# A change to a kernel

A Trainium2 kernel in Tile for eight cores. Each change is traced through the code before it is run; then its result is given, and at the end why.

## The inputs

From the reference program:

~~~python
D_MODEL = 1024
BATCH = 1
SEQ = 256
DEPTH = 2
CHUNK = 64
Q_BLOCK = 128
EPS = 1e-6
NEG_INF = -1e30
GM_WIDTH = 512
GM_GROUPS = 4
GM_CH = GM_WIDTH // GM_GROUPS
GM_SPAN = 128
MLA_HEADS = 4
MLA_Q_RANK = 256
MLA_KV_RANK = 128
MLA_NOPE = 128
MLA_ROPE = 64
MLA_V = 128
ROPE_THETA = 10000.0
DIFF_HEADS = 4
DIFF_HEAD = 64
DIFF_V = 2 * DIFF_HEAD
REL_BUCKETS = 32
REL_MAX_DIST = 128
N_BRANCH = 3
BRANCH_WIDTH = 512
FFN_DENSE = 2816
N_EXPERTS = 8
TOP_K = 2
FFN_EXPERT = 3584
N_DENSE = (DEPTH + 1) // 2
N_MOE = DEPTH // 2
A_COLS = 2 * GM_WIDTH
C_Q_COLS = DIFF_HEADS * 2 * DIFF_HEAD
C_K_COLS = DIFF_HEADS * 2 * DIFF_HEAD
C_V_COLS = DIFF_HEADS * DIFF_V
IN_SIZES = (A_COLS, MLA_Q_RANK, MLA_KV_RANK, MLA_ROPE, C_Q_COLS, C_K_COLS, C_V_COLS)
IN_SPLITS = tuple(int(v) for v in np.cumsum(IN_SIZES)[:-1])
IN_WIDTH = int(sum(IN_SIZES))
kernel_name = 'hybrid_gmlp_mla_diffattn_moe_encoder'
~~~

The reference program's inputs, by name, type and shape, before any split over the cores:

~~~text
x: bfloat16 [1, 256, 1024]
g_mix: bfloat16 [2, 1024]
w_in: bfloat16 [2, 1024, 3008]
gm_ln_g: bfloat16 [2, 512]
gm_ln_b: bfloat16 [2, 512]
gm_w_s: bfloat16 [2, 4, 128, 128]
gm_b_s: bfloat16 [2, 4, 128]
mla_g_cq: bfloat16 [2, 256]
mla_g_ckv: bfloat16 [2, 128]
mla_w_uq: bfloat16 [2, 256, 768]
mla_w_ukv: bfloat16 [2, 128, 1024]
diff_lq1: bfloat16 [2, 64]
diff_lk1: bfloat16 [2, 64]
diff_lq2: bfloat16 [2, 64]
diff_lk2: bfloat16 [2, 64]
diff_g_sub: bfloat16 [2, 128]
rel_bias: bfloat16 [32, 4]
w_gate: bfloat16 [2, 3, 1024, 1024]
b_gate: bfloat16 [2, 3, 1024]
w_branch: bfloat16 [2, 3, 512, 1024]
w_o: bfloat16 [2, 1024, 1024]
g_ffn: bfloat16 [2, 1024]
ffn_w1: bfloat16 [1, 1024, 2816]
ffn_w3: bfloat16 [1, 1024, 2816]
ffn_w2: bfloat16 [1, 2816, 1024]
moe_router: bfloat16 [1, 1024, 8]
moe_w1: bfloat16 [1, 8, 1024, 3584]
moe_w3: bfloat16 [1, 8, 1024, 3584]
moe_w2: bfloat16 [1, 8, 3584, 1024]
g_final: bfloat16 [1024]
~~~

## The kernel

This version passes the check below. Parts that the changes do not touch are left out, as marked.

~~~python
import math
from contextlib import ExitStack
import ml_dtypes
import numpy as np
import concourse.bass as bass
from concourse import mybir
BF = mybir.dt.bfloat16
FH = mybir.dt.float16
F32 = mybir.dt.float32
ALU = mybir.AluOpType
ACTF = mybir.ActivationFunctionType
AX = mybir.AxisListType
ALL = ("core_a", "core_b", "hbm")
HEAD = ("core_a", "core_b")
EPS = 1e-6
NRING = 13
DEPTH = 4
def input_shard_spec():
    return {
        "mla_w_uq": (None, None, HEAD),
        "mla_w_ukv": (None, None, HEAD),
        "gm_w_s": (None, HEAD, None, None),
# ... lines 23 to 30 left out
        "ffn_w3": (None, None, ALL),
        "ffn_w2": (None, ALL, None),
        "moe_w1": (None, ALL, None, None),
        "moe_w3": (None, ALL, None, None),
        "moe_w2": (None, ALL, None, None),
    }
def _consts():
    bf = ml_dtypes.bfloat16
    i = np.arange(128)
    ident = np.eye(128)
    tri = (i[:, None] < i[None, :]).astype(np.float32)
    cm = (i[:, None] // 64 <= i[None, :] // 64).astype(np.float32)
    iota = np.broadcast_to(i[None, :], (128, 128)).astype(np.float32)
    c128 = np.concatenate([ident, tri, cm, iota], 1).astype(bf)
    t = np.arange(256)
    msk = np.where(t[None, :] // 64 <= t[:, None] // 64, 0.0, -1e30).astype(bf)
    rel = np.arange(-255, 256)
    nb, me = 16, 8
    ret = np.where(rel > 0, nb, 0)
    n = np.abs(rel)
    nf = np.maximum(n, 1).astype(np.float32)
    large = me + (np.log(nf / np.float32(me)) / np.float32(math.log(128 / me)) * np.float32(nb - me)).astype(np.int32)
    large = np.minimum(large, nb - 1)
    buck = ret + np.where(n < me, n, large)
    oh = np.zeros((2, 32, 512), np.float32)
    for qb in range(2):
        j = np.arange(383)
        oh[qb][buck[j + 255 - 127 - 128 * qb], j] = 8.0
    oh = oh.reshape(64, 512).astype(bf)
    pos = np.arange(256, dtype=np.float32)
    inv = np.float32(10000.0) ** (-np.arange(0, 64, 2, dtype=np.float32) / np.float32(64))
    ang = pos[:, None] * inv[None, :]
    cos, sin = np.cos(ang).T, np.sin(ang).T
    cosT = np.concatenate([cos, cos], 0)
    sinT = np.concatenate([-sin, sin], 0)
    ropek = np.concatenate([cosT, sinT], 1).astype(np.float16)
    cs = np.concatenate([cosT, sinT], 0)
    ropeq = np.concatenate([cs[:, :128], cs[:, 128:]], 0).astype(np.float16)
    sel = np.zeros((8, 130), np.float32)
    sel[4:6, 0:128] = 1.0 / 128
    sel[0:4, 128] = 1.0 / 256
    sel[4:6, 129] = 1.0 / 128
    return c128, msk, oh, ropek, ropeq, sel
def kernel(tc, ins, outs):
    nc = tc.nc
    V, S, T, G = nc.vector, nc.scalar, nc.tensor, nc.gpsimd
# ... lines 77 to 80 left out
    qoff = qb * 128
    c128_np, msk_np, oh_np, ropek_np, ropeq_np, sel_np = _consts()
    c128_d = nc.inline_tensor(c128_np, name="c128_d")
    msk_d = nc.inline_tensor(msk_np, name="msk_d")
    oh_d = nc.inline_tensor(oh_np, name="oh_d")
    ropek_d = nc.inline_tensor(ropek_np, name="ropek_d")
    ropeq_d = nc.inline_tensor(ropeq_np, name="ropeq_d")
    sel_d = nc.inline_tensor(sel_np, name="sel_d")
    scr_d = nc.dram_tensor("scr_d", [128 * 512 + 512], F32)
    es = ExitStack()
    sb = es.enter_context(tc.sbuf_pool(name="sb", bufs=1))
    ring = es.enter_context(tc.sbuf_pool(name="ring", bufs=NRING))
    pp = es.enter_context(tc.psum_pool(name="pp", bufs=6))
    py = es.enter_context(tc.psum_pool(name="py", bufs=1))
    wk = es.enter_context(tc.sbuf_pool(name="wk", bufs=8))
    def t_(shape, name, dt=FH, tag=None):
        return sb.tile(shape, dt, name=name, tag=tag or name)
    def w_(shape, name, dt=F32):
        n = int(np.prod(shape[1:]))
        big = n * (4 if dt == F32 else 2) > 512
        full = wk.tile([128, 256], F32 if big else FH, name=name, tag="k1" if big else "k5")
        v = full[0:shape[0], :]
        if big and dt != F32:
            v = v.bitcast(dt)
        if not big and dt == F32:
            v = v.bitcast(F32)
        v = v[:, 0:n]
        if len(shape) == 3:
            v = v.rearrange("p (a b) -> p a b", a=shape[1])
        return v
    def slot(name):
        return ring.tile([128, 4096], BF, name=name, tag="r")
    cnt = [0]
    def ps(dt=F32, n=512):
        cnt[0] += 1
        return pp.tile([128, n], dt, name=f"ps{cnt[0]}", tag="p")
    xtok = t_([128, 2, 1024], "xtok", BF, tag="bigA")
    x2d = ins["x"][0]
    xtr = xtok[:]
    nc.sync.dma_start(out=xtok[:, 0, :], in_=x2d[0:128, :])
    nc.scalar.dma_start(out=xtok[:, 1, :], in_=x2d[128:256, :])
    c128 = t_([128, 4, 128], "c128", BF)
    nc.scalar.dma_start(out=c128[:], in_=c128_d[:, :].rearrange("p (a f) -> p a f", a=4))
    ident, tri, cmk, iota = c128[:, 0, :], c128[:, 1, :], c128[:, 2, :], c128[:, 3, :]
    gmr = t_([128, 8], "gmr", BF)
    nc.scalar.dma_start(out=gmr[:], in_=ins["g_mix"][0].rearrange("(p k) -> p k", k=8))
    sel_c = t_([8, 130], "sel_c", F32)
    nc.gpsimd.dma_start(out=sel_c[:], in_=sel_d[:, :])
    vrows = t_([64, 128], "vrows", BF)
    V.memset(vrows[:], 1.0)
    R_CQ, R_CKV, R_GF, R_GM1, R_BG, R_LNG, R_LNB, R_SUB = 0, 8, 12, 14, 15, 21, 23, 25
    SYN = mybir.DependencyInfo(mybir.DependencyClass.Sync, mybir.DependencyReason.DATA)
    order = []
    def big(o, i):
        d = nc.sync.dma_start(out=o, in_=i)
        if len(order) >= DEPTH:
            tc.add_manual_dep(d.ins, order[-DEPTH].ins.name, SYN, reason="pace")
        order.append(d)
        return d
    def vrow(r, n, src, w=128):
        nc.gpsimd.dma_start(out=vrows[r:r + n, 0:w], in_=src)
    Wl = {}
    def load_win(l):
        wlu = t_([128, 8, 128], f"wlu{l}", BF, tag="wlu")
        w = slot(f"win{l}")[:, 0:3584].rearrange("p (k f) -> p k f", k=8)
        Wl["wlu", l], Wl["win", l] = wlu, w
        src = ins["w_in"][l].rearrange("(p k) f -> p k f", k=8)
        c7 = (pid + 1) // 8
        def ld(o, off, n):
            big(o, src[:, :, bass.ds(off, n)])
# ... lines 151 to 157 left out
    def load_mid(l):
# ... lines 159 to 163 left out
        wb = sl[:, 1024:2048].rearrange("p (n k f) -> p n k f", n=2, k=4)
        c = t_([128, 128], f"wsp{l}", BF, tag="wsp")
        d = t_([64, 128], f"bsb{l}", BF, tag="bsb")
        Wl["wuq", l], Wl["wukv", l], Wl["wsp", l], Wl["bsb", l] = a, b, c, d
        Wl["wa", l], Wl["wb", l] = wa, wb
# ... lines 169 to 174 left out
    def dup_mid(l):
        sl, a = Wl["slm", l], Wl["wuq", l]
        G.tensor_copy(a[0:64, :, 192:224], a[0:64, :, 160:192])
        G.tensor_copy(a[0:64, :, 224:256], a[0:64, :, 128:160])
        G.tensor_copy(sl[64:128, 2048:3584], sl[0:64, 2048:3584])
    def dup_a(l):
        sl = Wl["slm", l]
        G.tensor_copy(sl[64:128, 0:1024], sl[0:64, 0:1024])
    def load_b(l):
# ... lines 184 to 196 left out
        for h in range(2):
            big(wo[:, h * 4:h * 4 + 4, :], wos[:, h * 4:h * 4 + 4, :])
    chunks = {}
    fw = {}
    def load_ffn13():
        for nm in ("ffn_w1", "ffn_w3"):
            fw[nm] = slot(nm)[:, 0:2816].rearrange("p (k f) -> p k f", k=8)
        for h in range(0, 8, 2):
            for nm in ("ffn_w1", "ffn_w3"):
                src = ins[nm][0].rearrange("(p k) f -> p k f", k=8)
                big(fw[nm][:, h:h + 2, :], src[:, h:h + 2, :])
    def load_ffn2():
        w = slot("ffn_w2")[:, 0:3072].rearrange("p (k f) -> p k f", k=3)
        fw["ffn_w2"] = w
        for m in range(2):
            big(w[:, m, :], ins["ffn_w2"][0, m * 128:m * 128 + 128])
        big(w[0:96, 2, :], ins["ffn_w2"][0, 256:352, :])
    def q_chunk(j):
        def f13(nm):
            def f():
                w = slot(f"{nm}_{j}")[:].rearrange("p (k f) -> p k f", k=8)
                chunks[nm, j] = w
                src = ins["moe_" + nm][0, 0, :, j * 512:(j + 1) * 512].rearrange("(k p) f -> p k f", p=128)
                for h in range(0, 8, 2):
                    big(w[:, h:h + 2, :], src[:, h:h + 2, :])
            return f
        def f2():
            w = slot(f"w2_{j}")[:].rearrange("p (k f) -> p k f", k=4)
            chunks["w2", j] = w
            src = ins["moe_w2"][0, 0, j * 512:(j + 1) * 512, :].rearrange("(k p) f -> p k f", p=128)
            for h in range(4):
                big(w[:, h:h + 1, :], src[:, h:h + 1, :])
        return [f13("w1"), f13("w3"), f2]
    pend = [load_ffn13, load_ffn2, lambda: load_win(1), lambda: load_mid(1), lambda: load_b(1)]
    for j in range(7):
        pend += q_chunk(j)
    def pump(n):
        for _ in range(n):
            if pend:
                pend.pop(0)()
# ... lines 237 to 258 left out
    latL = t_([128, 8, 256], "latL")
    gsL = t_([128, 8, 4], "gsL", F32)
    aL = t_([128, 8, 256], "aL")
    bL = t_([128, 8, 2, 128], "bL")
    cL = t_([128, 8, 128], "cL")
    mL = t_([128, 8, 256], "mL")
    m2L = t_([128, 8, 256], "m2L")
# ... lines 266 to 269 left out
    NS = 32
    semi = [0]
    with tc.collective(replica_groups=[list(range(8))], shared_outs=[b[:] for b in (xgL, stL, latL, gsL, aL, bL, cL, mL, m2L, ffL, fsL, stL2, lsL)], sems=NS) as cc:
        def send(dst, src, pat="R p f -> S p R f", kind="repeat", **kw):
            s = cc.sems[semi[0]]
            semi[0] += 1
            inc = cc.remote_dma_broadcast_einops(dst, src, remote_sem=s, **{kind: pat}, **kw)
            return s, inc, dst
        def send_pk(dst, src):
            return send(dst, src, "R (j k) f -> S (R j) k f", sizes={"k": 8})
        def send_row(dst, src):
            return send(dst, src, "R p f -> S (R p) f")
        def recv(h):
            cc.wait_inc(h[0], h[1], acquire=[h[2]])
        ms = ExitStack()
        ms.enter_context(tc.manual_schedule())
        S.preload_act_table_set("natural_log_exp_and_others")
        onesb = t_([128, 128], "onesb")
# ... lines 288 to 295 left out
        identh = t_([128, 128], "identh")
        gm0 = t_([128, 8], "gm0", F32)
        V.tensor_copy(gm0[:], gmr[:])
        def rstd(o, i, n):
            p = int(o.shape[0])
            S.activation(o, i, ACTF.Ln, scale=1.0 / n, bias=epst[0:p, :])
            return S.activation(o, o, ACTF.Exp, scale=-0.5)
        def row_stats(dst, x32, name):
            sq = w_([128, 256], name + "q", BF)
            S.activation(sq, x32, ACTF.Square)
            p = ps()
            T.matmul(p[0:1, 0:256], lhsT=onesb[:, 0:1], rhs=sq, start=True, stop=True)
            st = t_([1, 256], name + "s", F32)
            V.tensor_copy(st[:], p[0:1, 0:256])
            return send_row(dst, st[:])
        def rows_r(land, name):
            p = ps()
            T.matmul(p[:, 0:256], lhsT=onesf[0:8, :], rhs=land, start=True, stop=True)
            rb = t_([128, 256], f"rB{name}", F32, tag="rB")
            rstd(rb[:], p[:, 0:256], 1024)
            return rb
        def rows_rt(land, name):
            p = ps()
            for b in range(2):
                T.matmul(p[:, b:b + 1], lhsT=land[:, b * 128:(b + 1) * 128], rhs=onesf[0:8, 0:1], start=True, stop=True)
            rt = t_([128, 2], f"rt{name}", F32, tag="rt")
            rstd(rt[:], p[:, 0:2], 1024)
            return rt
        def sigm(o, x, o2=None):
            S.activation(x, x, ACTF.Exp, scale=-1.0)
            S.activation(x, x, ACTF.Ln, bias=1.0)
            S.activation(o, x, ACTF.Exp, scale=-1.0)
        def gelu_a(x, tmp):
            V.tensor_tensor(tmp, x, x, ALU.mult)
            V.tensor_scalar(tmp, tmp, 0.044715 * 1.5957691216057308, 1.5957691216057308, ALU.mult, ALU.add)
            V.tensor_tensor(tmp, tmp, x, ALU.mult)
            V.tensor_scalar(tmp, tmp, -40.0, None, ALU.max)
            sigm(tmp, tmp)
# ... lines 334 to 361 left out
        def vc(r, n=128):
            return vec[0:n, r:r + 1]
# ... lines 364 to 371 left out
        def prep_bias():
            rbs = t_([32, 128], "rbs", BF)
            V.tensor_copy(rbs[:], rbh[:, bass.ds(hd, 1)].to_broadcast([32, 128]))
            p = ps()
            T.matmul(p[:, 0:512], lhsT=rbs[:], rhs=oh[:], start=True, stop=True)
            tb = t_([128, 512], "tb", F32, tag="j2b")
            S.activation(tb[:], p[:, 0:512], ACTF.Copy)
            nc.gpsimd.dma_start(out=scr_d[0:128 * 512].rearrange("(p f) -> p f", f=512), in_=tb[:])
            bm = t_([128, 256], "bm", F32)
            Wl["bm"] = bm
            nc.gpsimd.dma_start(out=bm[:], in_=scr_d[127:127 + 128 * 511].rearrange("(p f) -> p f", f=511)[:, 0:256])
        def prep_lam():
            lp = w_([128, 4, 64], "lp", F32).rearrange("p (m l) f -> p m l f", m=2)
            ls = t_([128, 2, 2], "ls", F32)
            for m in range(2):
                V.tensor_tensor(lp[:, m], lt[:, 2 * m], lt[:, 2 * m + 1], ALU.mult)
            V.tensor_reduce(ls[:], lp, AX.X, ALU.add)
            S.activation(ls[:], ls[:], ACTF.Exp)
            V.tensor_tensor(nlam[:], ls[:, 1], ls[:, 0], ALU.subtract)
            for l in range(2):
                li = 0.8 - 0.6 * math.exp(-0.3 * l)
                V.tensor_scalar(nlam[:, l:l + 1], nlam[:, l:l + 1], -li, None, ALU.add)
                V.tensor_scalar(gsub[:, l:l + 1], vc(R_SUB + l), 1.0 - li, None, ALU.mult)
        WT, Bc = {}, {}
        def prep_mid(l):
            p = ps(BF, 1024)
            T.transpose(p[:, 0:128], Wl["wsp", l][:], ident)
            wt = t_([128, 128], f"wt{l}", BF, tag="wt")
            V.tensor_tensor(wt[:], p[:, 0:128], cmk, ALU.mult)
            p2 = ps()
            T.matmul(p2[0:64, 0:128], lhsT=onesb[:, 0:64], rhs=wt[:], start=True, stop=True)
            bc = t_([64, 128], f"bc{l}", F32, tag="bc")
            bh = w_([64, 128], f"bh{l}", F32)
            S.activation(bh, Wl["bsb", l][:], ACTF.Copy)
            V.scalar_tensor_tensor(bc[:], p2[0:64, 0:128], lbh[:, l:l + 1], bh, ALU.mult, ALU.add)
            WT[l], Bc[l] = wt, bc
        rB = t_([128, 256], "rB0", F32, tag="rB")
        dg = w_([128, 2, 128], "dg0", F32)
        for b in range(2):
            V.tensor_scalar(dg[:, b, :], identf[:], r_tok[:, b:b + 1], None, ALU.mult)
        V.tensor_copy(identh[:], ident)
        def load_small2():
            for i, nm in enumerate(("diff_lq1", "diff_lk1", "diff_lq2", "diff_lk2")):
                nc.gpsimd.dma_start(out=lt[:, i], in_=ins[nm][:, :].unsqueeze(0).to_broadcast([128, 2, 64]))
            nc.gpsimd.dma_start(out=ropek[:], in_=ropek_d[:, :])
            nc.gpsimd.dma_start(out=ropeq[:], in_=ropeq_d[bass.ds(qoff, 128), :])
            nc.gpsimd.dma_start(out=router[:], in_=ins["moe_router"][0, bass.ds(pid * 128, 128), :])
            nc.gpsimd.dma_start(out=gfin[:], in_=ins["g_final"][bass.ds(pid * 128, 128)].unsqueeze(0).to_broadcast([128, 128]))
        for l in range(2):
            win, wlu = Wl["win", l], Wl["wlu", l]
            xs_ = [xT] if l else [xT, xTl]
            def proj(o, wk_, sl_=slice(0, 256), srcs=None):
                srcs = srcs or xs_
                n = len(srcs) * 8
                i = 0
                for x_ in srcs:
                    for k in range(8):
                        T.matmul(o, lhsT=wk_(k), rhs=x_[:, k, sl_], start=(i == 0), stop=(i == n - 1))
                        i += 1
            if l == 1:
                recv(hS)
                rB = rows_r(fsL[:], "1")
                r_tok = rows_rt(fsL[:], "1")
                recv(hX)
            plu = ps()
            pl, pu = plu[:, 0:256], None
            if l == 0:
                proj(plu[:, 0:256], lambda k: wlu[:, k, :])
                prb = ps()
                T.matmul(prb[:, 0:256], lhsT=onesf[:], rhs=dg.rearrange("p b f -> p (b f)"), start=True, stop=True)
                S.activation(rB[:], prb[:, 0:256], ACTF.Copy)
            else:
                for k in range(8):
                    T.matmul(plu[:, 0:256], lhsT=wlu[:, k, :], rhs=xT[:, k, :], start=(k == 0), stop=False)
            pv = ps()
            pvv = pv[:, 0:384].rearrange("p (b f) -> p b f", b=2)
            def proj_v():
                for b in range(2):
                    n = len(xs_) * 8
                    i = 0
                    for x_ in xs_:
                        for k in range(8):
                            T.matmul(pvv[:, b, :], lhsT=x_[:, k, b * 128:(b + 1) * 128], rhs=win[:, k, 256:448], start=(i == 0), stop=(i == n - 1))
                            i += 1
            if l == 1:
                proj_v()
                recv(hXl)
                for k in range(8):
                    T.matmul(plu[:, 0:256], lhsT=wlu[:, k, :], rhs=m2L[:, k, :], start=False, stop=(k == 7))
            lf = w_([64, 256], f"lf{l}", F32)
            V.tensor_tensor(lf, plu[0:64, 0:256], rB[0:64, :], ALU.mult)
            gl = glat[:, l, bass.ds(pid, 1)]
            lat = t_([128, 256], f"lat{l}")
            S.activation(lat[0:64, :], lf, ACTF.Copy, scale=gl)
            hE0 = send(latL[0:64], lat[0:64, :])
            V.scalar_tensor_tensor(lat[64:128, :], lf, gl, lat[0:64, :], ALU.mult, ALU.subtract)
            hE1 = send(latL[64:128], lat[64:128, :])
            lsq = w_([64, 256], f"lsq{l}", BF)
            S.activation(lsq, lf, ACTF.Square)
            pq2 = ps()
            T.matmul(pq2[0:1, 0:256], lhsT=onesb[0:64, 0:1], rhs=lsq, start=True, stop=True)
            lss = t_([1, 256], f"lss{l}", F32)
            S.activation(lss[:], pq2[0:1, 0:256], ACTF.Copy)
            hLS = send_row(lsL[:], lss[:])
            ur = t_([64, 256], f"ur{l}", F32, tag="ur")
            V.tensor_tensor(ur[:], plu[64:128, 0:256], rB[64:128, :], ALU.mult)
            if l == 0:
                proj_v()
                load_mid(0)
                prep_bias()
                load_b(0)
                load_small2()
                dup_mid(0)
                pump(8)
            pdq = ps()
            proj(pdq[:, 0:128], lambda k: win[:, k, 0:128], bass.ds(qoff, 128))
            pdk = ps()
            proj(pdk[:, 0:256], lambda k: win[:, k, 128:256])
            gx = w_([128, 2, 64], f"gx{l}", F32)
            V.tensor_tensor(gx, pvv[:, :, 0:64], r_tok[:].unsqueeze(2).to_broadcast([128, 2, 64]), ALU.mult)
            dv = t_([128, 2, 128], f"dv{l}", tag="dv")
            for b in range(2):
                S.activation(dv[:, b, :], pvv[:, b, 64:192], ACTF.Copy, scale=r_tok[:, b:b + 1])
            dq = w_([128, 128], f"dq{l}", FH)
            V.tensor_tensor(dq, pdq[:, 0:128], rB[:, bass.ds(qoff, 128)], ALU.mult)
            gt = w_([128, 2, 64], f"gt{l}", F32)
            gelu_a(gx, gt)
            dk = w_([128, 256], f"dk{l}", FH)
            V.tensor_tensor(dk, pdk[:, 0:256], rB[:], ALU.mult)
            if l == 0:
                V.tensor_tensor(BM8[:], Wl["bm"][:], msk[:], ALU.add)
            mx = t_([128, 2], f"mx{l}", F32, tag="mx")
            spv = []
            for m in range(2):
                sp = ps()
                spv.append(sp)
                T.matmul(sp[:, 0:256], lhsT=dq[m * 64:(m + 1) * 64, :], rhs=dk[m * 64:(m + 1) * 64, :], start=True, stop=False)
                T.matmul(sp[:, 0:256], lhsT=ident, rhs=BM8[:], start=False, stop=True)
            for m in range(2):
                V.tensor_reduce(mx[:, m:m + 1], spv[m][:, 0:256], AX.X, ALU.max)
            V.tensor_scalar(mx[:], mx[:], -0.125, None, ALU.mult)
            gv = t_([128, 2, 64], f"gv{l}", F32, tag="gv")
            V.tensor_tensor(gv[:], gt, gx, ALU.mult)
            P = w_([128, 2, 256], f"P{l}", FH)
# ... lines 516 to 526 left out
            V.tensor_tensor(lsum[:, 1:2], lsum[:, 1:2], nlam[:, l:l + 1], ALU.mult)
            aw = w_([128, 256], f"aw{l}", FH)
            aw2 = w_([128, 256], f"aw2{l}", FH)
            V.tensor_scalar(aw2, P[:, 0, :], lsum[:, 0:1], None, ALU.mult)
            V.scalar_tensor_tensor(aw, P[:, 1, :], lsum[:, 1:2], aw2, ALU.mult, ALU.add)
# ... lines 532 to 534 left out
            def gate_mm(n):
                p = ps()
                gps[n] = p
                proj(p[:, 0:256], lambda k: wg[:, n * 8 + k, :])
            def gate_post(n):
                gp = w_([128, 256], f"gp{l}{n}", F32)
                V.tensor_tensor(gp, gps[n][:, 0:256], rB[:], ALU.mult)
                V.tensor_scalar(gp, gp, hbg[:, l * 3 + n:l * 3 + n + 1], -40.0, ALU.add, ALU.max)
                tt = t_([128, 256], f"tg{l}{n}", F32, tag=f"tg{n}")
                sigm(tt[:], gp)
                tg[n] = tt
            tp = ps(FH, 1024)
            for b in range(2):
                T.transpose(tp[:, b * 128:(b + 1) * 128], aw[:, b * 128:(b + 1) * 128], identh[:])
            aT = w_([128, 256], f"aT{l}", FH)
            V.tensor_copy(aT, tp[:, 0:256])
            po = ps()
            for b in range(2):
                T.matmul(po[:, 0:128], lhsT=dv[:, b, :], rhs=aT[:, b * 128:(b + 1) * 128], start=(b == 0), stop=(b == 1))
            sq = w_([128, 128], f"sq{l}", BF)
            S.activation(sq, po[:, 0:128], ACTF.Square)
            pn = ps()
            T.matmul(pn[:, 0:128], lhsT=onesb[:], rhs=sq, start=True, stop=True)
            recv(hE0)
            recv(hE1)
            wuq, wukv = Wl["wuq", l], Wl["wukv", l]
            k1 = w_([64, 256], f"k1{l}", FH)
            k2 = w_([64, 256], f"k2{l}", FH)
            V.tensor_tensor(k1, latL[0:64, 6, :], ropek[:, 0:256], ALU.mult)
            V.tensor_tensor(k2, latL[0:64, 7, :], ropek[:, 256:512], ALU.mult)
            kr = w_([128, 256], f"kr{l}", FH)
            V.tensor_tensor(kr[0:64, :], k1, k2, ALU.add)
            V.tensor_tensor(kr[64:128, :], k1, k2, ALU.add)
            pq = ps()
            for k in range(4):
                T.matmul(pq[:, 0:128], lhsT=wuq[:, k, 0:128], rhs=latL[:, k, bass.ds(qoff, 128)], start=(k == 0), stop=(k == 3))
            for k in range(4):
                T.matmul(pq[:, 128:256], lhsT=wuq[:, k, 128:256], rhs=latL[:, k, bass.ds(qoff, 128)], start=(k == 0), stop=(k == 3))
# ... lines 573 to 628 left out
            for b in range(2):
                T.transpose(tp[:, b * 128:(b + 1) * 128], Pn[:, b * 128:(b + 1) * 128], identh[:])
            g2 = t_([128, 2], f"g2{l}", F32, tag="g2")
            V.tensor_tensor(g2[:], gr[:, 0:2], gr[:, 0:2], ALU.mult)
            mT = w_([128, 256], f"mT{l}", FH)
            V.tensor_copy(mT, tp[:, 0:256])
            V.tensor_tensor(g2[:], gr[:, 2:4], g2[:], ALU.subtract)
# ... lines 636 to 641 left out
            bS = t_([128, 2, 128], f"bS{l}")
            S.activation(bS[:, 0, :], po[:, 0:128], ACTF.Copy)
            V.tensor_tensor(bS[:, 1, :], po[:, 0:128], bS[:, 0, :], ALU.subtract)
            hB = send(bL[:].rearrange("p r a f -> p r (a f)"), bS[:].rearrange("p a f -> p (a f)"))
            vf = w_([128, 2, 64], f"vf{l}", F32)
            vh = w_([128, 4, 64], f"vh{l}", FH)
            for b in range(2):
                V.tensor_scalar(vf[:, b, :], gv[:, b, :], gr[:, b:b + 1], g2[:, b:b + 1], ALU.subtract, ALU.mult)
            S.activation(vh[:, 0:2, :], vf, ACTF.Copy)
            V.tensor_tensor(vh[:, 2:4, :], vf, vh[:, 0:2, :], ALU.subtract)
            ut = t_([64, 256], f"ut{l}", F32, tag="ut")
# ... lines 653 to 665 left out
            aS = t_([128, 256], f"aS{l}")
            S.activation(aS[0:64, :], am, ACTF.Copy)
            V.tensor_tensor(aS[64:128, :], am, aS[0:64, :], ALU.subtract)
            hA = send(aL[:], aS[:])
            gate_post(1)
            gate_post(0)
            if l == 0:
                tpx = ps()
                for b in range(2):
                    T.matmul(tpx[:, b * 128:(b + 1) * 128], lhsT=xtok[:, b, bass.ds(pid * 128, 128)], rhs=ident, start=True, stop=True)
                V.tensor_copy(xo[:], tpx[:, 0:256])
            recv(hC)
            pc = ps()
            for h in range(4):
                T.matmul(pc[:, 0:256], lhsT=wb[:, 1, h, :], rhs=cL[:, 2 * h:2 * h + 2, :].rearrange("p r f -> p (r f)"), start=(h == 0), stop=(h == 3))
            mc = w_([128, 256], f"mc{l}", F32)
            V.tensor_tensor(mc, tg[2][:], pc[:, 0:256], ALU.mult)
            recv(hB)
            pb = ps()
            for i in range(8):
                h, hl = i % 4, i // 4
                T.matmul(pb[:, 0:256].rearrange("p (r f) -> p r f", r=2), lhsT=wb[:, 0, h, :], rhs=bL[:, 2 * h:2 * h + 2, hl, :], start=(i == 0), stop=(i == 7))
            mb = w_([128, 256], f"mb{l}", F32)
            V.tensor_tensor(mb, tg[1][:], pb[:, 0:256], ALU.mult)
            V.tensor_tensor(mc, mc, mb, ALU.add)
            recv(hA)
            pa = ps()
            for r in range(8):
                T.matmul(pa[:, 0:256], lhsT=wa[:, r, :], rhs=aL[:, r, :], start=(r == 0), stop=(r == 7))
            mb2 = w_([128, 256], f"mb2{l}", F32)
            V.tensor_tensor(mb2, tg[0][:], pa[:, 0:256], ALU.mult)
            mS = t_([128, 256], f"mS{l}")
            if l == 0:
                V.tensor_tensor(mc, mc, mb2, ALU.add)
                S.activation(mS[:], mc, ACTF.Copy)
                hM = send_pk(mL[:], mS[:])
                mSl = t_([128, 256], "mSl")
                V.tensor_tensor(mSl[:], mc, mS[:], ALU.subtract)
                hMl = send_pk(m2L[:], mSl[:])
            else:
                V.tensor_tensor(mS[:], mc, mb2, ALU.add)
                hM = send_pk(mL[:], mS[:])
            if l == 0:
                pump(2)
            recv(hM)
            pw = ps()
            for k in range(8):
                T.matmul(pw[:, 0:256], lhsT=wo[:, k, :], rhs=mL[:, k, :], start=(k == 0), stop=(l == 1 and k == 7))
            if l == 0:
                recv(hMl)
                for k in range(8):
                    T.matmul(pw[:, 0:256], lhsT=wo[:, k, :], rhs=m2L[:, k, :], start=False, stop=(k == 7))
            xo1 = t_([128, 256], f"xoa{l}", F32)
            V.tensor_tensor(xo1[:], pw[:, 0:256], xo[:], ALU.add)
            if l == 0:
                xg = t_([128, 256], "xgS0")
                V.tensor_scalar(xg[:], xo1[:], vc(R_GF), None, ALU.mult)
                hS = row_stats(fsL[:], xo1[:], "stx0")
                hX = send_pk(xgL[:], xg[:])
                V.tensor_scalar(rg[:], router[:], vc(R_GF + 1), None, ALU.mult)
                w1, w3, w2 = fw["ffn_w1"], fw["ffn_w3"], fw["ffn_w2"]
                acts = []
                pfs = []
                recv(hS)
                rBf = rows_r(fsL[:], "f")
                S.preload_act_table_set("exp_and_others")
                recv(hX)
                for m in range(3):
                    mw = 128 if m < 2 else 96
                    p = ps()
                    for k in range(8):
                        T.matmul(p[0:mw, 0:256], lhsT=w1[:, k, m * 128:m * 128 + mw], rhs=xgL[:, k, :], start=(k == 0), stop=(k == 7))
                    for k in range(8):
                        T.matmul(p[0:mw, 256:512], lhsT=w3[:, k, m * 128:m * 128 + mw], rhs=xgL[:, k, :], start=(k == 0), stop=(k == 7))
                    a1 = w_([128, 256], f"fa{m}", F32)
                    V.tensor_tensor(a1[0:mw], p[0:mw, 0:256], rBf[0:mw], ALU.mult)
                    th = w_([128, 256], f"fth{m}", F32)
                    S.activation(th[0:mw], a1[0:mw], ACTF.Tanh, scale=0.5)
                    V.scalar_tensor_tensor(a1[0:mw], th[0:mw], 1.0, a1[0:mw], ALU.add, ALU.mult)
                    ac = t_([128, 256], f"fac{m}")
                    V.tensor_tensor(ac[0:mw], a1[0:mw], p[0:mw, 256:512], ALU.mult)
                    acts.append((ac, mw))
                S.preload_act_table_set("natural_log_exp_and_others")
                yS = t_([128, 8, 256], "yS", tag="bigA")
                for o in range(8):
                    p = ps()
                    for m in range(3):
                        ac, mw = acts[m]
                        T.matmul(p[:, 0:256], lhsT=w2[0:mw, m, o * 128:(o + 1) * 128], rhs=ac[0:mw], start=(m == 0), stop=(m == 2))
                    if o % 2:
                        S.activation(yS[:, o, :], p[:, 0:256], ACTF.Copy)
                    else:
                        V.tensor_copy(yS[:, o, :], p[:, 0:256])
                hY = send(ffL[:], yS[:], "R p S f -> S p R f", "rearrange")
                pump(4)
                dup_mid(1)
                dup_a(1)
                prep_mid(1)
                recv(hY)
                p = ps()
                for r in range(8):
                    T.matmul(p[:, 0:256], lhsT=ident, rhs=ffL[:, r, :], start=(r == 0), stop=(r == 7))
                xo2 = t_([128, 256], "xo2", F32)
                V.scalar_tensor_tensor(xo2[:], p[:, 0:256], 0.5, rBf[:], ALU.mult, ALU.mult)
                V.tensor_tensor(xo2[:], xo2[:], xo1[:], ALU.add)
                xg = t_([128, 256], "xgS1")
                V.tensor_scalar(xg[:], xo2[:], vc(R_GM1), None, ALU.mult)
                hS = row_stats(fsL[:], xo2[:], "stx1")
                hX = send_pk(xgL[:], xg[:])
                xgl = t_([128, 256], "xgSl")
                V.scalar_tensor_tensor(xgl[:], xo2[:], vc(R_GM1), xg[:], ALU.mult, ALU.subtract)
                hXl = send_pk(m2L[:], xgl[:])
                xT = xgL
                xo = xo2
# ... lines 780 to 784 left out
        xgt = t_([128, 256], "xgS2")
        S.activation(xgt[:], p[:, 0:256], ACTF.Copy)
        hX = send(aL[:], xgt[:])
        sqx = w_([128, 256], "sqx", F32)
        S.activation(sqx, xo1[:], ACTF.Square)
        p = ps()
        for b in range(2):
            T.matmul(p[:, b * 9:b * 9 + 8], lhsT=xo1[:, b * 128:(b + 1) * 128], rhs=rg[:], start=True, stop=True)
            T.matmul(p[:, b * 9 + 8:b * 9 + 9], lhsT=sqx[:, b * 128:(b + 1) * 128], rhs=onesf[:, 0:1], start=True, stop=True)
        st = t_([128, 18], "stS2", F32)
        V.tensor_copy(st[:], p[:, 0:18])
        hS = send(stL[:], st[:])
        pump(3)
        recv(hS)
        lg = t_([128, 2, 9], "lg", F32)
        V.tensor_reduce(lg[:].rearrange("p b f -> p (b f)"), stL[:].rearrange("p r f -> p f r"), AX.X, ALU.add)
        rm = t_([128, 2], "rm", F32)
        rstd(rm[:], lg[:, :, 8], 1024)
        lx = t_([128, 2, 8], "lx", F32)
        V.tensor_tensor(lx[:], lg[:, :, 0:8], rm[:].unsqueeze(2).to_broadcast([128, 2, 8]), ALU.mult)
        top = t_([128, 2, 8], "top", F32)
        for b in range(2):
            V.max(top[:, b, :], lx[:, b, :])
        own = t_([128, 2], "own", F32)
        V.tensor_copy(own[:], lx[:, :, bass.ds(pid, 1)].rearrange("p b o -> p (b o)"))
        sel = t_([128, 2], "sel", F32)
        V.tensor_tensor(sel[:], own[:], top[:, :, 1], ALU.is_ge)
        selb = t_([128, 2], "selb")
        V.tensor_copy(selb[:], sel[:])
        pr = ps()
        T.matmul(pr[:, 0:1], lhsT=tri, rhs=selb[:, 0:1], start=True, stop=True)
        T.matmul(pr[:, 1:2], lhsT=tri, rhs=selb[:, 1:2], start=True, stop=False)
        T.matmul(pr[:, 1:2], lhsT=onesb[:], rhs=selb[:, 0:1], start=False, stop=True)
        ge = t_([128, 2, 2], "ge", F32)
        V.tensor_tensor(ge[:, 0, :], own[:], top[:, :, 0], ALU.subtract)
        V.tensor_tensor(ge[:, 1, :], top[:, :, 1], top[:, :, 0], ALU.subtract)
        V.tensor_scalar(ge[:, 0, :], ge[:, 0, :], 0.0, None, ALU.min)
        S.activation(ge[:], ge[:], ACTF.Exp)
        V.tensor_scalar(ge[:, 1, :], ge[:, 1, :], 1.0, None, ALU.add)
        V.reciprocal(ge[:, 1, :], ge[:, 1, :])
        gate = t_([128, 2], "gate", F32)
        V.tensor_tensor(gate[:], ge[:, 0, :], ge[:, 1, :], ALU.mult)
        V.scalar_tensor_tensor(gate[:], gate[:], 0.5, sel[:], ALU.mult, ALU.mult)
        rs_ = t_([128, 2], "rs_", F32)
        V.tensor_tensor(rs_[:], rm[:], sel[:], ALU.mult)
        pos = t_([128, 2], "pos", F32)
        V.tensor_copy(pos[:], pr[:, 0:2])
        Pr = t_([128, 2, 128], "Pr")
        Pg = t_([128, 2, 128], "Pg")
        for b in range(2):
            V.tensor_scalar(Pr[:, b, :], iota, pos[:, b:b + 1], rs_[:, b:b + 1], ALU.is_equal, ALU.mult)
        recv(hX)
        S.preload_act_table_set("exp_and_others")
        hT = t_([128, 8, 128], "hT", tag="j2a")
        for h in range(2):
            p = ps()
            for k4 in range(4):
                for b in range(2):
                    T.matmul(p[:, k4 * 128:(k4 + 1) * 128], lhsT=aL[:, h * 4 + k4, b * 128:(b + 1) * 128], rhs=Pr[:, b, :], start=(b == 0), stop=(b == 1))
            (V.tensor_copy(hT[:, 0:4, :].rearrange("p k f -> p (k f)"), p[:]) if h == 0 else
             S.activation(hT[:, 4:8, :].rearrange("p k f -> p (k f)"), p[:], ACTF.Copy))
        for b in range(2):
            V.tensor_scalar(Pg[:, b, :], iota, pos[:, b:b + 1], gate[:, b:b + 1], ALU.is_equal, ALU.mult)
        p = ps(FH, 1024)
        for b in range(2):
            T.transpose(p[:, b * 128:(b + 1) * 128], Pg[:, b, :], identh[:])
        PgT = t_([128, 256], "PgT")
        V.tensor_copy(PgT[:], p[:, 0:256])
        mth = t_([128, 2, 512], "mth", F32, tag="xT0")
        yps = py.tile([128, 1024], F32, name="yps", tag="y")
        for j in range(7):
            w1, w3, w2 = chunks["w1", j], chunks["w3", j], chunks["w2", j]
            pa_, pb_ = ps(), ps()
            for m in range(4):
                for k in range(8):
                    T.matmul(pa_[:, m * 128:(m + 1) * 128], lhsT=w1[:, k, m * 128:(m + 1) * 128], rhs=hT[:, k, :], start=(k == 0), stop=(k == 7))
            for m in range(4):
                for k in range(8):
                    T.matmul(pb_[:, m * 128:(m + 1) * 128], lhsT=w3[:, k, m * 128:(m + 1) * 128], rhs=hT[:, k, :], start=(k == 0), stop=(k == 7))
            th = mth[:, j % 2, :]
            S.activation(th, pa_[:], ACTF.Tanh, scale=0.5)
            V.scalar_tensor_tensor(th, th, 1.0, pa_[:], ALU.add, ALU.mult)
            ac = t_([128, 512], f"mac{j}", tag=f"mac{j % 2}")
            V.tensor_tensor(ac[:], th, pb_[:], ALU.mult)
            for m in range(4):
                for n in range(2):
                    T.matmul(yps[:, n * 512:(n + 1) * 512], lhsT=ac[:, m * 128:(m + 1) * 128], rhs=w2[:, m, n * 512:(n + 1) * 512],
                             start=(j == 0 and m == 0), stop=(j == 6 and m == 3))
            pump(3)
        S.preload_act_table_set("natural_log_exp_and_others")
        ysb = t_([128, 1024], "ysb", tag="j2b")
        V.tensor_copy(ysb[:, 0:512], yps[:, 0:512])
        S.activation(ysb[:, 512:1024], yps[:, 512:1024], ACTF.Copy)
        yd = t_([128, 2, 1024], "yd", tag="bigA")
        for n in range(2):
            for b in range(2):
                p = ps()
                T.matmul(p[:], lhsT=PgT[:, b * 128:(b + 1) * 128], rhs=ysb[:, n * 512:(n + 1) * 512], start=True, stop=True)
                if b:
                    S.activation(yd[:, b, n * 512:(n + 1) * 512], p[:], ACTF.Copy)
                else:
                    V.tensor_copy(yd[:, b, n * 512:(n + 1) * 512], p[:])
        hY = send(ffL[:].rearrange("p r (b f) -> p r b f", b=2), yd[:].rearrange("p b (s f) -> p b s f", s=8), "R p b S f -> S p R b f", "rearrange")
        recv(hY)
        p = ps()
        for b in range(2):
            T.matmul(p[:, b * 128:(b + 1) * 128], lhsT=xo1[:, b * 128:(b + 1) * 128], rhs=identf[:], start=True, stop=False)
            for r in range(8):
                T.matmul(p[:, b * 128:(b + 1) * 128], lhsT=ident, rhs=ffL[:, r, b * 128:(b + 1) * 128], start=False, stop=(r == 7))
        yo = w_([128, 2, 128], "yo", F32)
        fs = t_([128, 2], "fs", F32)
# ... lines 896 to 898 left out
        V.tensor_tensor(fo[:].rearrange("p (b f) -> p b f", b=2), p[:, 0:256].rearrange("p (b f) -> p b f", b=2), gfin[:].unsqueeze(1).to_broadcast([128, 2, 128]), ALU.mult)
        hS = send(stL2[:], fs[:])
        hO = send(xgL[:], fo[:])
        recv(hS)
        rf = t_([128, 2], "rf", F32)
        V.tensor_reduce(rf[:], stL2[:].rearrange("p r f -> p f r"), AX.X, ALU.add)
        rstd(rf[:], rf[:], 1024)
        recv(hO)
        osb = t_([128, 2, 8, 128], "osb", BF, tag="bigA")
        for b in range(2):
            V.tensor_scalar(osb[:, b], xgL[:, :, b * 128:(b + 1) * 128], rf[:, b:b + 1], None, ALU.mult)
        ms.close()
    nc.sync.dma_start(out=out[0, 0:128, :], in_=osb[:, 0].rearrange("p k f -> p (k f)"))
    nc.scalar.dma_start(out=out[0, 128:256, :], in_=osb[:, 1].rearrange("p k f -> p (k f)"))
    es.close()
~~~

## The check

Each version is built for the chip and then run in the instruction-level simulator with its race detector on. The run must end, and the outputs must be finite and agree with the reference within bounds. A version can fail by a data race, a semaphore race, a deadlock, NaN or inf, wrong values, a read of memory that it has not written, or a refusal by the build. The simulator fills memory that was never written with NaN and refuses most reads of bytes that still belong to an earlier tile. Tile gives a tile its slot at its first write; tiles of one tag take their slots in the order in which the code first writes them, while other ready work may be reordered; a deadlock over slots is found when the kernel is built.

## Change 1, to the kernel above

~~~diff
--- before.py
+++ after.py
@@ -40,7 +40,7 @@
     ident = np.eye(128)
     tri = (i[:, None] < i[None, :]).astype(np.float32)
     cm = (i[:, None] // 64 <= i[None, :] // 64).astype(np.float32)
-    iota = np.broadcast_to(i[None, :], (128, 128)).astype(np.float32)
+    iota = np.broadcast_to(np.arange(256)[None, :], (128, 256)).astype(np.float32)
     c128 = np.concatenate([ident, tri, cm, iota], 1).astype(bf)
     t = np.arange(256)
     msk = np.where(t[None, :] // 64 <= t[:, None] // 64, 0.0, -1e30).astype(bf)
@@ -90,9 +90,9 @@
     es = ExitStack()
     sb = es.enter_context(tc.sbuf_pool(name="sb", bufs=1))
     ring = es.enter_context(tc.sbuf_pool(name="ring", bufs=NRING))
-    pp = es.enter_context(tc.psum_pool(name="pp", bufs=6))
-    py = es.enter_context(tc.psum_pool(name="py", bufs=1))
     wk = es.enter_context(tc.sbuf_pool(name="wk", bufs=8))
+    eps_ = ExitStack()
+    pool = {"p": eps_.enter_context(tc.psum_pool(name="pp", bufs=8))}
     def t_(shape, name, dt=FH, tag=None):
         return sb.tile(shape, dt, name=name, tag=tag or name)
     def w_(shape, name, dt=F32):
@@ -113,15 +113,16 @@
     cnt = [0]
     def ps(dt=F32, n=512):
         cnt[0] += 1
-        return pp.tile([128, n], dt, name=f"ps{cnt[0]}", tag="p")
+        return pool["p"].tile([128, n], dt, name=f"ps{cnt[0]}", tag="p")
     xtok = t_([128, 2, 1024], "xtok", BF, tag="bigA")
     x2d = ins["x"][0]
     xtr = xtok[:]
     nc.sync.dma_start(out=xtok[:, 0, :], in_=x2d[0:128, :])
     nc.scalar.dma_start(out=xtok[:, 1, :], in_=x2d[128:256, :])
-    c128 = t_([128, 4, 128], "c128", BF)
-    nc.scalar.dma_start(out=c128[:], in_=c128_d[:, :].rearrange("p (a f) -> p a f", a=4))
-    ident, tri, cmk, iota = c128[:, 0, :], c128[:, 1, :], c128[:, 2, :], c128[:, 3, :]
+    c128 = t_([128, 5, 128], "c128", BF)
+    nc.scalar.dma_start(out=c128[:], in_=c128_d[:, :].rearrange("p (a f) -> p a f", a=5))
+    ident, tri, cmk = c128[:, 0, :], c128[:, 1, :], c128[:, 2, :]
+    iota = c128[:, 3:5, :].rearrange("p a f -> p (a f)")
     gmr = t_([128, 8], "gmr", BF)
     nc.scalar.dma_start(out=gmr[:], in_=ins["g_mix"][0].rearrange("(p k) -> p k", k=8))
     sel_c = t_([8, 130], "sel_c", F32)
@@ -487,6 +488,7 @@
             proj(pdq[:, 0:128], lambda k: win[:, k, 0:128], bass.ds(qoff, 128))
             pdk = ps()
             proj(pdk[:, 0:256], lambda k: win[:, k, 128:256])
+            pump(2 - l)
             gx = w_([128, 2, 64], f"gx{l}", F32)
             V.tensor_tensor(gx, pvv[:, :, 0:64], r_tok[:].unsqueeze(2).to_broadcast([128, 2, 64]), ALU.mult)
             dv = t_([128, 2, 128], f"dv{l}", tag="dv")
@@ -705,8 +707,6 @@
             else:
                 V.tensor_tensor(mS[:], mc, mb2, ALU.add)
                 hM = send_pk(mL[:], mS[:])
-            if l == 0:
-                pump(2)
             recv(hM)
             pw = ps()
             for k in range(8):
@@ -715,6 +715,7 @@
                 recv(hMl)
                 for k in range(8):
                     T.matmul(pw[:, 0:256], lhsT=wo[:, k, :], rhs=m2L[:, k, :], start=False, stop=(k == 7))
+            pump(2)
             xo1 = t_([128, 256], f"xoa{l}", F32)
             V.tensor_tensor(xo1[:], pw[:, 0:256], xo[:], ALU.add)
             if l == 0:
@@ -757,7 +758,7 @@
                     else:
                         V.tensor_copy(yS[:, o, :], p[:, 0:256])
                 hY = send(ffL[:], yS[:], "R p S f -> S p R f", "rearrange")
-                pump(4)
+                pump(3)
                 dup_mid(1)
                 dup_a(1)
                 prep_mid(1)
@@ -794,7 +795,7 @@
         st = t_([128, 18], "stS2", F32)
         V.tensor_copy(st[:], p[:, 0:18])
         hS = send(stL[:], st[:])
-        pump(3)
+        G.memset(mL[:], 0.0)
         recv(hS)
         lg = t_([128, 2, 9], "lg", F32)
         V.tensor_reduce(lg[:].rearrange("p b f -> p (b f)"), stL[:].rearrange("p r f -> p f r"), AX.X, ALU.add)
@@ -812,74 +813,124 @@
         selb = t_([128, 2], "selb")
         V.tensor_copy(selb[:], sel[:])
         pr = ps()
+        for b in range(2):
+            T.matmul(pr[:, 2:3], lhsT=onesb[:], rhs=selb[:, b:b + 1], start=(b == 0), stop=(b == 1))
         T.matmul(pr[:, 0:1], lhsT=tri, rhs=selb[:, 0:1], start=True, stop=True)
         T.matmul(pr[:, 1:2], lhsT=tri, rhs=selb[:, 1:2], start=True, stop=False)
         T.matmul(pr[:, 1:2], lhsT=onesb[:], rhs=selb[:, 0:1], start=False, stop=True)
+        n32 = t_([1, 1], "n32", mybir.dt.int32)
+        V.tensor_scalar(n32[:], pr[0:1, 2:3], 1.0, None, ALU.max)
+        pos = t_([128, 2], "pos", F32)
+        V.tensor_copy(pos[:], pr[:, 0:2])
+        rs_ = t_([128, 2], "rs_", F32)
+        V.tensor_tensor(rs_[:], rm[:], sel[:], ALU.mult)
+        Pr = cL[:].rearrange("p r f -> p (r f)").bitcast(BF)[:, 0:512].rearrange("p (b f) -> p b f", b=2)
+        Pg = cL[:].rearrange("p r f -> p (r f)")[:, 512:1024].rearrange("p (b f) -> p b f", b=2)
+        for b in range(2):
+            V.tensor_scalar(Pr[:, b, :], iota, pos[:, b:b + 1], rs_[:, b:b + 1], ALU.is_equal, ALU.mult)
+        def load_n(eng):
+            return eng.value_load(n32[0:1, 0:1], min_val=1, max_val=256)
+        n_pe, n_ac, n_dv = load_n(T), load_n(S), load_n(V)
+        s_pe, s_ac, s_dv = T.shape_register(0), S.shape_register(0), V.shape_register(0)
+        T.move_shape([s_pe], [[(1, n_pe)]])
+        S.move_shape([s_ac], [[(1, n_ac), (256, 2)]])
+        V.move_shape([s_dv], [[(1, n_dv), (256, 2)]])
+        S.preload_act_table_set("exp_and_others")
         ge = t_([128, 2, 2], "ge", F32)
         V.tensor_tensor(ge[:, 0, :], own[:], top[:, :, 0], ALU.subtract)
         V.tensor_tensor(ge[:, 1, :], top[:, :, 1], top[:, :, 0], ALU.subtract)
         V.tensor_scalar(ge[:, 0, :], ge[:, 0, :], 0.0, None, ALU.min)
+        eps_.close()
+        es2 = ExitStack()
+        pool["p"] = es2.enter_context(tc.psum_pool(name="pp2", bufs=4))
+        py = es2.enter_context(tc.psum_pool(name="py", bufs=1))
+        recv(hX)
+        hT = m2L[:].bitcast(BF)
+        for h in range(4):
+            p = ps()
+            for k2 in range(2):
+                for b in range(2):
+                    T.matmul(p[:, k2 * 256:(k2 + 1) * 256].shape_from_register(s_pe), lhsT=aL[:, h * 2 + k2, b * 128:(b + 1) * 128],
+                             rhs=Pr[:, b, :].shape_from_register(s_pe), start=(b == 0), stop=(b == 1))
+            o_, i_ = hT[:, h * 2:h * 2 + 2, :], p[:].rearrange("p (k f) -> p k f", k=2)
+            if h % 2:
+                S.activation(o_.shape_from_register(s_ac), i_.shape_from_register(s_ac), ACTF.Copy)
+            else:
+                V.tensor_copy(o_.shape_from_register(s_dv), i_.shape_from_register(s_dv))
         S.activation(ge[:], ge[:], ACTF.Exp)
         V.tensor_scalar(ge[:, 1, :], ge[:, 1, :], 1.0, None, ALU.add)
         V.reciprocal(ge[:, 1, :], ge[:, 1, :])
         gate = t_([128, 2], "gate", F32)
         V.tensor_tensor(gate[:], ge[:, 0, :], ge[:, 1, :], ALU.mult)
         V.scalar_tensor_tensor(gate[:], gate[:], 0.5, sel[:], ALU.mult, ALU.mult)
-        rs_ = t_([128, 2], "rs_", F32)
-        V.tensor_tensor(rs_[:], rm[:], sel[:], ALU.mult)
-        pos = t_([128, 2], "pos", F32)
-        V.tensor_copy(pos[:], pr[:, 0:2])
-        Pr = t_([128, 2, 128], "Pr")
-        Pg = t_([128, 2, 128], "Pg")
-        for b in range(2):
-            V.tensor_scalar(Pr[:, b, :], iota, pos[:, b:b + 1], rs_[:, b:b + 1], ALU.is_equal, ALU.mult)
-        recv(hX)
-        S.preload_act_table_set("exp_and_others")
-        hT = t_([128, 8, 128], "hT", tag="j2a")
-        for h in range(2):
-            p = ps()
-            for k4 in range(4):
+        PgT = t_([128, 2, 256], "PgT")
+        def scatter_prep():
+            for b in range(2):
+                V.tensor_scalar(Pg[:, b, :], iota, pos[:, b:b + 1], gate[:, b:b + 1], ALU.is_equal, ALU.mult)
+            p = ps(FH, 1024)
+            for t in range(2):
                 for b in range(2):
-                    T.matmul(p[:, k4 * 128:(k4 + 1) * 128], lhsT=aL[:, h * 4 + k4, b * 128:(b + 1) * 128], rhs=Pr[:, b, :], start=(b == 0), stop=(b == 1))
-            (V.tensor_copy(hT[:, 0:4, :].rearrange("p k f -> p (k f)"), p[:]) if h == 0 else
-             S.activation(hT[:, 4:8, :].rearrange("p k f -> p (k f)"), p[:], ACTF.Copy))
-        for b in range(2):
-            V.tensor_scalar(Pg[:, b, :], iota, pos[:, b:b + 1], gate[:, b:b + 1], ALU.is_equal, ALU.mult)
-        p = ps(FH, 1024)
-        for b in range(2):
-            T.transpose(p[:, b * 128:(b + 1) * 128], Pg[:, b, :], identh[:])
-        PgT = t_([128, 256], "PgT")
-        V.tensor_copy(PgT[:], p[:, 0:256])
-        mth = t_([128, 2, 512], "mth", F32, tag="xT0")
-        yps = py.tile([128, 1024], F32, name="yps", tag="y")
-        for j in range(7):
-            w1, w3, w2 = chunks["w1", j], chunks["w3", j], chunks["w2", j]
+                    T.transpose(p[:, t * 256 + b * 128:t * 256 + b * 128 + 128], Pg[:, b, t * 128:(t + 1) * 128], identh[:])
+            V.tensor_copy(PgT[:].rearrange("p t f -> p (t f)"), p[:, 0:512])
+        mth = bL[:].rearrange("p r a f -> p (r a f)").bitcast(F32).rearrange("p (a f) -> p a f", a=2)
+        macs = latL[:].rearrange("p r f -> p (r f)").bitcast(BF).rearrange("p (a m f) -> p a m f", a=4, m=2)
+        yT = py.tile([128, 8, 256], F32, name="yT", tag="y")
+        yTs = mL
+        def up(j, h):
+            w1, w3 = chunks["w1", j], chunks["w3", j]
             pa_, pb_ = ps(), ps()
-            for m in range(4):
-                for k in range(8):
-                    T.matmul(pa_[:, m * 128:(m + 1) * 128], lhsT=w1[:, k, m * 128:(m + 1) * 128], rhs=hT[:, k, :], start=(k == 0), stop=(k == 7))
-            for m in range(4):
-                for k in range(8):
-                    T.matmul(pb_[:, m * 128:(m + 1) * 128], lhsT=w3[:, k, m * 128:(m + 1) * 128], rhs=hT[:, k, :], start=(k == 0), stop=(k == 7))
-            th = mth[:, j % 2, :]
+            for p, w in ((pa_, w1), (pb_, w3)):
+                for m in range(2):
+                    for k in range(8):
+                        T.matmul(p[:, m * 256:(m + 1) * 256].shape_from_register(s_pe), lhsT=w[:, k, (h * 2 + m) * 128:(h * 2 + m + 1) * 128],
+                                 rhs=hT[:, k, :].shape_from_register(s_pe), start=(k == 0), stop=(k == 7))
+            th = mth[:, h, :]
             S.activation(th, pa_[:], ACTF.Tanh, scale=0.5)
             V.scalar_tensor_tensor(th, th, 1.0, pa_[:], ALU.add, ALU.mult)
-            ac = t_([128, 512], f"mac{j}", tag=f"mac{j % 2}")
-            V.tensor_tensor(ac[:], th, pb_[:], ALU.mult)
-            for m in range(4):
-                for n in range(2):
-                    T.matmul(yps[:, n * 512:(n + 1) * 512], lhsT=ac[:, m * 128:(m + 1) * 128], rhs=w2[:, m, n * 512:(n + 1) * 512],
-                             start=(j == 0 and m == 0), stop=(j == 6 and m == 3))
+            ac = macs[:, (j % 2) * 2 + h]
+            V.tensor_tensor(ac.rearrange("p m f -> p (m f)"), th, pb_[:], ALU.mult)
+        def down(j, o, h):
+            w2 = chunks["w2", j]
+            for m in range(2):
+                T.matmul(yT[:, o, :].shape_from_register(s_pe), lhsT=w2[:, h * 2 + m, o * 128:(o + 1) * 128],
+                         rhs=macs[:, (j % 2) * 2 + h, m, :].shape_from_register(s_pe),
+                         start=(j == 0 and h == 0 and m == 0 and o % 2 == 0), stop=(j == 6 and h == 1 and m == 1), skip_group_check=True)
+        for j in range(7):
+            up(j, 0)
+            if j:
+                for o in range(8):
+                    down(j - 1, o, 0)
+            up(j, 1)
+            if j:
+                for o in range(8):
+                    down(j - 1, o, 1)
+            if j == 0:
+                scatter_prep()
             pump(3)
+        for o in range(8):
+            down(6, o, 0)
+        for q in range(4):
+            for o in (2 * q, 2 * q + 1):
+                down(6, o, 1)
+            o_, i_ = yTs[:, 2 * q:2 * q + 2, :], yT[:, 2 * q:2 * q + 2, :]
+            if q % 2:
+                S.activation(o_.shape_from_register(s_ac), i_.shape_from_register(s_ac), ACTF.Copy)
+            else:
+                V.tensor_copy(o_.shape_from_register(s_dv), i_.shape_from_register(s_dv))
+        ysb = t_([128, 2, 1024], "ysb", tag="j4")
+        for t in range(2):
+            p = ps(FH, 1024)
+            for o in range(8):
+                T.transpose(p[:, o * 128:(o + 1) * 128], yTs[:, o, t * 128:(t + 1) * 128], identh[:])
+            V.tensor_copy(ysb[:, t, 0:512], p[:, 0:512])
+            S.activation(ysb[:, t, 512:1024], p[:, 512:1024], ACTF.Copy)
         S.preload_act_table_set("natural_log_exp_and_others")
-        ysb = t_([128, 1024], "ysb", tag="j2b")
-        V.tensor_copy(ysb[:, 0:512], yps[:, 0:512])
-        S.activation(ysb[:, 512:1024], yps[:, 512:1024], ACTF.Copy)
         yd = t_([128, 2, 1024], "yd", tag="bigA")
         for n in range(2):
             for b in range(2):
                 p = ps()
-                T.matmul(p[:], lhsT=PgT[:, b * 128:(b + 1) * 128], rhs=ysb[:, n * 512:(n + 1) * 512], start=True, stop=True)
+                for t in range(2):
+                    T.matmul(p[:], lhsT=PgT[:, t, b * 128:(b + 1) * 128], rhs=ysb[:, t, n * 512:(n + 1) * 512], start=(t == 0), stop=(t == 1))
                 if b:
                     S.activation(yd[:, b, n * 512:(n + 1) * 512], p[:], ACTF.Copy)
                 else:
@@ -908,6 +959,7 @@
         for b in range(2):
             V.tensor_scalar(osb[:, b], xgL[:, :, b * 128:(b + 1) * 128], rf[:, b:b + 1], None, ALU.mult)
         ms.close()
+    es2.close()
     nc.sync.dma_start(out=out[0, 0:128, :], in_=osb[:, 0].rearrange("p k f -> p (k f)"))
     nc.scalar.dma_start(out=out[0, 128:256, :], in_=osb[:, 1].rearrange("p k f -> p (k f)"))
     es.close()
~~~

### Trace

1. The diff in order.
- Constants: `iota` is 256 wide, so `c128` becomes [128,5,128] BF (+256 B).
- Pools: `pp` goes from 6 to 8 PSUM slots inside `eps_`, and `ps()` looks up `pool["p"]`. `py` is opened later.
- Pumps: a new `pump(2 - l)` after `pdk`; `pump(2)` moves behind the `pw` matmuls for both layers; 4 becomes 3; the `pump(3)` at `stS2` becomes `G.memset(mL[:], 0.0)`.
- Routing: `pr[:, 2:3]` counts tokens, `n32` goes into three registers, three shape registers are set, and `Pr` and `Pg` live in `cL`.
- PSUM swap: `eps_.close()`, then `pp2` (4 slots) and `py` with `yT` [128,8,256] F32.
- Expert: `hT` in `m2L`, `mth` in `bL`, `macs` in `latL`, `yTs` in `mL`; `down` lags `up` by one chunk; `ysb` is [128,2,1024] under tag `j4`.
- End: `es2.close()`.

2. `iota`. The concatenation is 3·128 + 256 = 640 columns, equal to 5·128. bf16 holds every integer to 256, so slot numbers 0 to 255 are exact. Each [128,1] scalar is F32. `is_equal` against `pos` therefore selects the right column.

3. Ring slots, assuming one slot per load in the partly left-out `load_win`, `load_mid` and `load_b`. Tiles 1-3 are layer 0, 4-6 the FFN, 7-9 layer 1, and 10-30 the chunks. At l=0 `pump(8)` reaches tile 12. The new `pump(2)` makes tiles 13 and 14; 14 takes the slot of `win0`, whose last printed readers, `proj_v`, `pdq` and `pdk`, stand just above. The `pump(2)` after `pw` makes 15 and 16, over mid0 and b0, past the last printed reads of `wa`, `wb` and `wo`. `pump(3)` makes 17-19 over the three FFN tiles, after the `o` loop. At l=1, `pump(1)` makes 20 over `win1`, and `pump(2)` makes 21 and 22.

4. The j loop. At j=0, `pump(3)` makes 23, 24 and 25 over `w1_0`, `w3_0` and `w2_0`. Does tile 25 (`w1_5`) deadlock, since `w2_0` is read by `down(0, ...)` only at j=1? The waiting DMA sits on the sync queue. The PE's next work is `up(1,0)`, using `w1_1` and `w3_1`, loaded as tiles 13 and 14 long before, and then `down(0,o,0)`. Nothing on that path waits for `w1_5`, so the DMA is freed during j=1. At j=1 tiles 26-28 behave alike, with 28 waiting for `down(1)`. At j=2 tiles 29 and 30 finish the list. No cycle appears.

5. Count and registers. `pr[:, 2:3]` is a closed two-matmul group before the group on column 0 starts. By the Trainium skill's PSUM page a starting matmul clears written bits of the bank and not data, so column 2 keeps its sum while columns 0 and 1 are built. `n32` is at least 1 by `ALU.max`, at most 256, and is written by V before the three loads. With zero tokens, n=1 and `Pr` is all zero. The PE register gives [n]; S and V get [2,n] with step 256, which fits `hT[:, h*2:h*2+2, :]` and `p` split by k.

6. Reused landing buffers. `cL` is 1024 halves: `Pr` has 0-511, `Pg` 512-1023. `bL` is 4096 B, giving 2×512 F32. `latL` is 2048 halves, giving 4×2×256. `m2L` last receives `hXl`, waited for at l=1; no layer-1 send targets it. `mL`, `bL`, `cL` and `latL` were received and read in layer 1, and no printed later send names them. `aL` keeps `recv(hX)` before the gather. The new owner of each buffer is its only writer.

7. PSUM totals. `pp` uses 8 banks and closes after `pos` and `n32` have copied `pr`. Then 4 banks of `pp2` plus `yT` at 8·256·4 = 8 KiB, or 4 banks, make 8. The space fits.

8. `yT` written bits. Two `o` share a bank. For j=0, h=0, m=0, o=0 starts and clears the bank; o=1 does not start, finds clear bits and overwrites; m=1 adds. For j=3 all add. At the end V or S reads bank q after `down(6, 2q..2q+1, 1)`, while the PE moves on to bank q+1. No accumulation is lost and no bank is shared.

9. Operand types. `aL` FH with `Pr` BF is a mixed matmul, as `wlu` BF with `xT` FH already is. `hT`, `macs` and `Pr` now round to bf16, about 2^-9 each. That costs accuracy, but the weights are bf16 too. Wrong values look unlikely from this alone.

10. Columns beyond n. Matmuls into `pa_` write `p[:, m * 256:(m + 1) * 256].shape_from_register(s_pe)`, only n columns of each 256. With top-2 of 8 experts over 256 tokens, n averages 64. So roughly columns 0-63 and 256-319 are written. Who writes 64-255 and 320-511 of this tile?

11. The readers: `S.activation(th, pa_[:], ACTF.Tanh, scale=0.5)` takes all 512 columns. `V.scalar_tensor_tensor(th, th, 1.0, pa_[:], ...)` and `V.tensor_tensor(ac..., th, pb_[:], ALU.mult)` do too. No memset of `pa_` or `pb_` exists. A starting matmul clears bits over the bank and not data, so unaddressed columns keep what the bank held. That is data of an earlier `ps` tile: the gather tiles before it wrote n columns as well, and below them lie tiles of the closed `pp`.

12. Does the surplus matter numerically? `down` reads `macs[...]` through `shape_from_register(s_pe)`, so only n columns go on; stale finite values would vanish. The read itself remains. The check refuses reads of bytes that still belong to an earlier tile, and NaN stands where nothing was ever written. For this read to be harmless, n would have to be 256 on that core, or the register-shaped write would have to count as the full 256 columns. The printed lines give no such cover.

13. Other partial writes. The gather copy reads `p` through `s_ac` and `s_dv`, exactly the n written columns, so it closes. `hT` is read through `s_pe` and closes. `yTs` is transposed over all 256 columns, but `G.memset(mL[:], 0.0)` covers the rest with zeros, and the copies out of `yT` use registers. Only `pa_` and `pb_` are left with full reads.

14. Scatter. `PgT[:, t, b*128..]` is slots by tokens and `ysb[:, t, ...]` slots by features; the t sum covers 256 slots. `PgT` is written whole in `scatter_prep` at j=0. `exp_and_others` holds exp and tanh, and the log set returns before the last `rstd`. The indices agree.

15. Space. Removed: `Pr` and `Pg` 1024 B, two `mac` tiles 2048 B. Added: `PgT` 512 B, `c128` 256 B, and `ysb` 4096 B if `j4` is a new tag. The growth is below 2 KiB and the total cannot be formed from the printed lines.

16. Weighing. Ring order, written bits, buffer reuse and shapes close. The one open place is the full-width read of `pa_` at j=0, h=0, first met at the Tanh on any core with n below 256. It is schedule-independent if ownership follows the bytes actually written. The forecast is a refused read of another tile's bytes; the doubt is whether a register-shaped write is credited in full.

Verdict before the run: it reads memory that it has not written, or goes out of bounds (chance of passing: 39 in 100).

### Result

The version read memory that it had not written, or went out of bounds.

~~~text
concourse.bass_interp.WorkerFailure: Worker process crashed during simulation: 1 (exit code 1), 2 (exit code 1), 3 (exit code 1), 4 (exit code 1), 5 (exit code 1), 6 (exit code 1), 7 (exit code 1), 8 (exit code 1)
Worker 1 raised RuntimeError: Attempt to read data for psum tensor ps87_1498 (id: 88) accessed memory that's potentially conflicting with
- ps8_266 (line 116, id: 8)
- ps79_1338 (line 116, id: 79)
~~~

## Trying a fix

Steps 10 to 12 found it. Counting back, assuming one ps() in the left-out lines before xgt, ps87 is the first pa_ after gather tiles ps83 to ps86; ps79, likely layer 1's pw, and ps8 still own some of its unwritten columns. Both pa_ and pb_ need every column defined.

~~~diff
--- before.py
+++ after.py
@@ -880,4 +880,6 @@
             w1, w3 = chunks["w1", j], chunks["w3", j]
             pa_, pb_ = ps(), ps()
+            V.memset(pa_[:], 0.0)
+            V.memset(pb_[:], 0.0)
             for p, w in ((pa_, w1), (pb_, w3)):
                 for m in range(2):
~~~

The memsets give all 512 columns to the new tiles. Starting matmuls overwrite the n addressed columns and leave zeros elsewhere, so Tanh and both products read finite, owned data. Each memset waits only for readers issued earlier, so four slots close no cycle, and no space is added. The remaining doubt is a second fault behind the first, in yT, the register-shaped copies or the reused landing buffers, none of which the failed run confirmed to the end. Chance of passing: 70 in 100.

The patched version passed the check.

The run confirms the cause; it was not made on a chip. Every column that the full-width reads take is now owned and defined. The patch only quiets the check: the surplus columns reached no result without it either. Naming ps79 and ps87 rests on a guess of one `ps()` in left-out lines. It adds 28 full-width memsets and gives up an overlap: after the first half, each `up` matmul group waits for a memset queued on V behind the previous half's products. No other printed place needs mending.

## Why change 1 failed

The deciding rule is the check's: it refuses most reads of bytes that still belong to an earlier tile, the full-width engine reads of `pa_` and `pb_` among them. A new tile owns only the columns written under it. Before the change, four fixed 128-column matmul outputs filled each `pa_` and `pb_` before the full-width reads.

On a chip only the checker's objection is lost: the Trainium skill's PSUM page says unwritten bytes keep readable old data, and `down` takes only n columns of `macs`, so the surplus reaches no result (not run).

The trace in hindsight. Steps 10 and 11 decided it. The pump counts recount: 18 of 26 loads are popped before the j loop, leaving 3, 3 and 2, and tile 25 is `w1_5`; the patched version's pass bears out that no cycle forms. If `j4` is a new tag, net growth in step 15 is 512 + 256 + 4096 − 3072 = 1792 B; its list leaves out `n32`, 4 B of data, and the bound of 2 KiB still holds. The result settles the doubt of steps 12 and 16: a register-shaped write is credited only with the columns it addresses. Steps 3 and 9 rest partly on left-out lines (ring loads, the dtype of `xgL`). The trace named no second fault, and the patched version showed none.

To carry over. When a fixed-width matmul output becomes register-sized, check every later read of that PSUM tile: one that keeps the full width needs each column already written under the same tile, or it must take the register's shape too.
